# A change to a kernel

A Trainium2 kernel in Tile. Each change is traced through the code before it is run; then its result is given, and at the end why.

## The inputs

From the reference program:

~~~python
D_MODEL = 1024
BATCH = 1
SEQ = 1024
DEPTH = 1
CHUNK = 64
P_DIM = 256
SB_HEAD_DIM = 64
SB_WIDTH = 3 * D_MODEL // 8
SB_HEADS = SB_WIDTH // SB_HEAD_DIM
SB_QBLOCK = 128
ML_HEADS = 4
ML_WIDTH = 3 * D_MODEL // 8
ML_HEAD_DIM = ML_WIDTH // ML_HEADS
CONV_K = 4
SGU_WIDTH = D_MODEL - SB_WIDTH - ML_WIDTH
SGU_GROUPS = 4
SGU_GROUP_DIM = SGU_WIDTH // SGU_GROUPS
SGU_BLOCK = 128
IN_SPLITS = (SB_WIDTH, SB_WIDTH, SB_WIDTH, ML_WIDTH, ML_WIDTH, ML_WIDTH, ML_WIDTH, ML_HEADS, ML_HEADS, SGU_WIDTH, SGU_WIDTH)
N_IN = 3 * SB_WIDTH + 4 * ML_WIDTH + 2 * ML_HEADS + 2 * SGU_WIDTH
N_GROUPS = 4
EXPERTS_PER_GROUP = 8
N_EXPERTS = N_GROUPS * EXPERTS_PER_GROUP
TOP_K = 2
D_EXPERT = D_MODEL // 4
MOE_BLOCK = 512
EPS = 1e-6
kernel_name = "hymba_style_sb_mlstm_gmlp_hmoe_ple"
F32 = jnp.float32
~~~

The reference program's inputs, by name, type and shape:

~~~text
x: float32 [1, 1024, 1024]
p: float32 [1, 1, 1024, 256]
norm1_g: float32 [1, 1024]
w_in: float32 [1, 1024, 3208]
conv_w: float32 [1, 4, 768]
conv_b: float32 [1, 768]
igate_b: float32 [1, 4]
fgate_b: float32 [1, 4]
mnorm_g: float32 [1, 384]
sb_out_g: float32 [1, 384]
sgu_ln_g: float32 [1, 256]
sgu_ln_b: float32 [1, 256]
sgu_w: float32 [1, 4, 128, 128]
sgu_b: float32 [1, 4, 128]
sgu_out_g: float32 [1, 256]
w_out: float32 [1, 1024, 1024]
norm2_g: float32 [1, 1024]
router_gw: float32 [1, 1024, 4]
router_gb: float32 [1, 4]
router_ew: float32 [1, 1024, 32]
router_eb: float32 [1, 32]
w_gate: float32 [1, 32, 1024, 256]
w_up: float32 [1, 32, 1024, 256]
w_down: float32 [1, 32, 256, 1024]
ple_norm_g: float32 [1, 1024]
ple_gate_w: float32 [1, 1024, 1024]
ple_proj_w: float32 [1, 256, 1024]
final_g: float32 [1024]
~~~

## The kernel

This version passes the check below. Parts that the changes do not touch are left out, as marked.

~~~python
import math
from contextlib import ExitStack
import concourse.bass as bass
import concourse.tile as tile
from concourse import mybir
from concourse.bass import ds
from concourse.masks import make_identity
from concourse._compat import with_exitstack
F32 = mybir.dt.float32
F16 = mybir.dt.float16
I32 = mybir.dt.int32
AF = mybir.ActivationFunctionType
OP = mybir.AluOpType
AX = mybir.AxisListType
PSUM = bass.MemoryType.PSUM
DRAM = bass.MemoryType.DRAM
P = 128
S = 1024
D = 1024
NT = S // P
KT = D // P
EPS = 1e-6
SW = 64.0
ISW = 1.0 / SW
HA = 6
DA = 64
WA = HA * DA
HM = 4
DM = 96
WM = HM * DM
WU = 256
NG = 4
CQA, CKA, CVA = 0, 384, 768
CQB, CKB, CVB, COB = 1152, 1536, 1920, 2304
CUC = 2696
NE = 32
EPG = 8
DE = 256
# ... lines 39 to 41 left out
NB = WM + 8
# ... lines 43 to 45 left out
def hybrid_kernel(ctx, tc, x, p, norm1_g, w_in, conv_w, conv_b, igate_b, fgate_b, mnorm_g, sb_out_g,
                  sgu_ln_g, sgu_ln_b, sgu_w, sgu_b, sgu_out_g, w_out, norm2_g,
                  router_gw, router_gb, router_ew, router_eb, w_gate, w_up, w_down,
                  ple_norm_g, ple_gate_w, ple_proj_w, final_g, out, dbg=None, stop=99):
    nc = tc.nc
    dbg = dbg or {}
    def pool(c, name, bufs=1, side="left", space=None):
        kw = {"space": space} if space is not None else {"side": side, "reuse_waits": "tile"}
        return c.enter_context(tc.tile_pool(name=name, bufs=bufs, **kw))
    const = pool(ctx, "const")
    dram = pool(ctx, "dram", space=DRAM)
    ps = pool(ctx, "ps", 1, space=PSUM)
    small = pool(ctx, "small", 4)
    jk = const.tile([P, D], F16, name="jk")
    turn = {}
    def bank(which, name, dt=F32, n=512):
        i = turn.get(which, 0)
        turn[which] = i + 1
        b = which[i % len(which)]
        return ps.tile([P, n], dt, tag="b" + b, name=name)
# ... lines 66 to 68 left out
    def rows(src, n):
        return bass.AP(tensor=src.tensor, offset=src.offset, ap=[[0, P], [1, n]])
    def rsq(ms, n, cnt, name, tag):
        a = small.tile([P, n], F32, name=name + "a", tag=tag + "a")
        nc.vector.tensor_scalar(a, ms, 1.0 / cnt, EPS, op0=OP.mult, op1=OP.add)
        r = small.tile([P, n], F32, name=name + "r", tag=tag + "r")
        nc.gpsimd.tensor_tensor(r, a, nhalf[:, :n], op=OP.pow)
        return r
    def rnorm(src, n, name, tag):
        ms = small.tile([P, 1], F32, name=name, tag=tag + "m")
        nc.scalar.activation(jk[:, :n], src, AF.Square, accum_out=ms)
        return rsq(ms, 1, n, name, tag)
    def split(hi, lo, src, scale):
        nc.scalar.activation(hi, src, AF.Copy, scale=scale)
        nc.vector.scalar_tensor_tensor(lo, src, scale, hi, op0=OP.mult, op1=OP.subtract)
# ... lines 84 to 87 left out
    nc.scalar.preload_act_table_set("natural_log_exp_and_others")
    nhalf = const.tile([P, 8], F32, name="nhalf")
    nc.vector.memset(nhalf, -0.5)
    ident = const.tile([P, P], F32, name="ident")
    make_identity(nc, ident)
    identh = const.tile([P, P], F16, name="identh")
    nc.vector.tensor_copy(identh, ident)
    negm = const.tile([P, P], F16, name="negm")
    nc.vector.memset(negm, 0.0)
    nc.gpsimd.affine_select(negm, negm, pattern=[[-1, P]], compare_op=OP.is_gt, fill=-60000.0,
                            base=0, channel_multiplier=1)
    wmask = const.tile([P, P], F32, name="wmask")
    nc.vector.memset(wmask, 0.0)
    nc.gpsimd.affine_select(wmask, wmask, pattern=[[1, P]], compare_op=OP.is_ge, fill=-1e30,
                            base=0, channel_multiplier=-1)
    tri = const.tile([P, P], F16, name="tri")
    nc.vector.memset(tri, 1.0)
    nc.gpsimd.affine_select(tri, tri, pattern=[[1, P]], compare_op=OP.is_gt, fill=0.0,
                            base=0, channel_multiplier=-1)
    ones = const.tile([P, P], F16, name="ones")
    nc.vector.memset(ones, 1.0)
# ... lines 109 to 123 stand in the diff
    tab = dram.tile([S * NE, 4], I32, name="tab")
    ys = dram.tile([2 * S, D], F32, name="ys")
    cL = ExitStack()
    hp = pool(cL, "hT")
    hTh = hp.tile([P, KT, S], F16, name="hTh")
    hTl = hp.tile([P, KT, S], F16, name="hTl")
    wp = pool(cL, "wp", 2)
    ev = pool(cL, "ev", 2)
    def load_w(name, cols):
        n = sum(c[1] for c in cols)
        wh = wp.tile([P, KT, NB], F16, name=name + "h", tag="wh")
        wl = wp.tile([P, KT, NB], F16, name=name + "l", tag="wl")
        parts = []
        for k0 in range(0, KT, 2):
            st = wp.tile([P, 2, NB], F32, name=f"{name}s{k0}", tag="wst", bufs=3)
            o = 0
            for c0, cn in cols:
                nc.sync.dma_start(st[:, :, o:o + cn],
                                  w_in[0, k0 * P:(k0 + 2) * P, c0:c0 + cn].rearrange("(k q) n -> q k n", q=P))
                o += cn
            parts.append((wh[:, k0:k0 + 2, :n], wl[:, k0:k0 + 2, :n], st[:, :, :n]))
        return wh, wl, parts
    def split_w(W):
        lo = lambda h, l, st: nc.vector.scalar_tensor_tensor(l, st, SW, h, op0=OP.mult, op1=OP.subtract)
        for n, (h, l, st) in enumerate(W[2]):
            if n:
                lo(*W[2][n - 1])
# ... lines 151 to 170 stand in the diff
    cA = ExitStack()
    vp = pool(cA, "vp", 1, "right")
# ... lines 173 to 247 stand in the diff
        sl = slice(half * 512, half * 512 + 512)
        if qp is not None:
            for q, R in ((0, A), (1, B)):
                nc.scalar.activation(QH[R, q, sl], qp[R], AF.Copy, scale=ISW)
            for q, R in ((0, A), (1, B)):
                nc.vector.scalar_tensor_tensor(QL[R, q, sl], qp[R], ISW, QH[R, q, sl], op0=OP.mult, op1=OP.subtract)
            yield
            for T in (QH, QL):
                nc.sync.dma_start(T[B, 0, sl], T[A, 0, sl])
                nc.sync.dma_start(T[A, 1, sl], T[B, 1, sl])
        else:
            for q, R in ((0, A), (1, B)):
                nc.scalar.activation(KS[R, q, sl], kp[R], AF.Copy, scale=ISW)
# ... lines 261 to 272 stand in the diff
        mv = u2.tile([P, NG, 2], F32, name=f"mv{i}", tag="mv")
        for g in range(NG):
            nc.vector.bn_stats(st[:, g], vt[:, g])
            nc.vector.bn_aggr(mv[:, g], st[:, g])
        r = rsq(mv[:, :, 1], NG, 1.0, f"rs{i}", "sv")
        yield
        vn = u2.tile([P, NG, 64], F32, name=f"vn{i}", tag="vn")
        for g in range(NG):
            nc.vector.tensor_scalar(vn[:, g], vt[:, g], mv[:, g, 0:1], r[:, g:g + 1], op0=OP.subtract, op1=OP.mult)
        vf = vn.rearrange("p g d -> p (g d)")
        nc.gpsimd.tensor_tensor(vf, vf, lgb[:, 0], op=OP.mult)
        nc.gpsimd.tensor_tensor(vf, vf, lgb[:, 1], op=OP.add)
        yield
        pm = bank("012", f"pm{i}")
        for g in range(NG):
            nc.tensor.matmul(pm[:, g * 64:(g + 1) * 64], swT[:, g], vn[:, g], start=True, stop=True)
        yield
        yc = u2.tile([P, WU], F32, name=f"yc{i}", tag="yc")
        for g in range(NG):
            gs = slice(g * 64, g * 64 + 64)
            nc.vector.scalar_tensor_tensor(yc[:, gs], pm[:, gs], vec[:, 46 + g:47 + g], u[:, gs],
                                           op0=OP.add, op1=OP.mult)
        yield
        r = rnorm(yc, WU, f"ru{i}", "su")
        yield
# ... lines 298 to 303 stand in the diff
            if n % 2 == 0 and n < 2 * NT:
                live.append(sgu(n // 2))
            for g in list(live):
# ... lines 307 to 316 stand in the diff
        nc.scalar.activation(zr, zr, AF.Ln, bias=one1)
        nc.scalar.activation(zr, zr, AF.Exp, scale=-1.0)
# ... lines 319 to 324 stand in the diff
    def vb_out(pz, t):
        zr = ev.tile([P, HM, DM + 1], F32, name=f"zvb{t}", tag="zr", bufs=3)
        nc.gpsimd.memset(zr[:, :, DM:], 1.0)
        nc.scalar.activation(zr[:, :, :DM], pz[:, :WM].rearrange("p (h d) -> p h d", h=HM), AF.Copy, scale=ISW)
        yield
        nc.sync.dma_start(zvb[t * P:(t + 1) * P, :], zr.rearrange("p h d -> p (h d)"))
    def proj_vb(W):
        for t in range(NT):
            yield projN(f"pvb{t}", W, WM, t), lambda pz: vb_out(pz, t)
    cxs = {}
    def conv_out(pz, jj, half):
        if half == 0:
            cxs[jj] = ev.tile([P, S + 3], F32, name=f"cx{jj}", tag="cx")
            nc.gpsimd.memset(cxs[jj][:, 0:3], 0.0)
        cx_ = cxs[jj]
        nc.scalar.activation(cx_[:, 3 + half * 512:3 + half * 512 + 512], pz, AF.Copy, scale=ISW)
        if half == 0:
            return
        yield
        ca = ev.tile([P, S], F32, name=f"ca{jj}", tag="ca")
        cw = lambda tp: vec[:, 16 + 6 * tp + jj:17 + 6 * tp + jj]
        nc.vector.tensor_scalar(ca, cx_[:, 3:], cw(3), vec[:, 40 + jj:41 + jj], op0=OP.mult, op1=OP.add)
        nc.vector.scalar_tensor_tensor(ca, cx_[:, 2:2 + S], cw(2), ca, op0=OP.mult, op1=OP.add)
        yield
        for tp in (1, 0):
            nc.vector.scalar_tensor_tensor(ca, cx_[:, tp:tp + S], cw(tp), ca, op0=OP.mult, op1=OP.add)
        sg = cx_[:, 0:S]
        nc.vector.tensor_scalar(sg, ca, -1.0, ZCLAMP, op0=OP.mult, op1=OP.min)
        yield
        nc.scalar.activation(sg, sg, AF.Exp)
        nc.scalar.activation(sg, sg, AF.Ln, bias=one1)
        yield
        nc.scalar.activation(sg, sg, AF.Exp, scale=-1.0)
        nc.gpsimd.tensor_tensor(ca, ca, sg, op=OP.mult)
        nc.sync.dma_start(zqk[jj * P:(jj + 1) * P, :], ca)
    def proj_conv(b, W):
        for j in range(3):
            for half in range(2):
# ... lines 363 to 426 stand in the diff
        def scores(self):
            QH, QL, KS = QKS[self.h // 2]
            h, i, n, q = self.h, self.i, self.n, self.h % 2
            tsl = slice(i * P, i * P + P)
            self.z = []
            for s0 in range(0, n, 512):
                m = min(512, n - s0)
                pz = bank("34", f"z{h}{i}{s0}")
                nc.tensor.matmul(pz[:, :m], QH[:, q, tsl], KS[:, q, s0:s0 + m], start=True, stop=False)
                last = s0 + m == n
                nc.tensor.matmul(pz[:, :m], QL[:, q, tsl], KS[:, q, s0:s0 + m], start=False, stop=not last)
                if last:
                    nc.tensor.matmul(pz[:, m - P:m], identh, negm, start=False, stop=True)
                self.z.append((s0, m, pz))
        def clamp(self):
            self.w = 512 if self.n <= 512 else S
            self.zc = at.tile([P, self.w], F32, name=f"zc{self.h}{self.i}", tag=f"zc{self.w}")
            for s0, m, pz in self.z:
                nc.vector.tensor_scalar(self.zc[:, s0:s0 + m], pz[:, :m], 0.125, ZCLAMP, op0=OP.mult, op1=OP.min)
        def softplus(self):
            self.sp = at.tile([P, self.w], F32, name=f"sp{self.h}{self.i}", tag=f"sp{self.w}", bufs=1)
            nc.scalar.activation(self.sp[:, :self.n], self.zc[:, :self.n], AF.Exp)
            nc.scalar.activation(self.sp[:, :self.n], self.sp[:, :self.n], AF.Ln, bias=one1)
        def sums(self):
            n, sp = self.n, self.sp[:, :self.n]
            nc.vector.tensor_tensor_scan(sp[:, ::-1], one1.to_broadcast([P, n]), sp[:, ::-1],
                                         0.0, op0=OP.mult, op1=OP.add)
            nc.gpsimd.tensor_tensor(self.zc[:, :n], self.zc[:, :n], sp, op=OP.subtract)
        def weights(self):
            nc.scalar.activation(self.zc[:, :self.n], self.zc[:, :self.n], AF.Exp)
        def turned(self):
            h, i = self.h, self.i
            self.t = []
            for s0 in range(0, i + 1, 4):
                m = min(4, i + 1 - s0)
                pt = bank("56", f"at{h}{i}{s0}")
                for b in range(m):
                    nc.tensor.transpose(pt[:, b * P:(b + 1) * P], self.zc[:, (s0 + b) * P:(s0 + b + 1) * P], ident)
                self.t.append((m, pt))
        def high(self):
            self.a = []
            for s, (m, pt) in enumerate(self.t):
                ah = at.tile([P, 512], F16, name=f"ah{self.h}{self.i}{s}", tag="ah", bufs=3)
                nc.scalar.activation(ah[:, :m * P], pt[:, :m * P], AF.Copy)
                self.a.append(ah)
        def low(self):
            for s, (m, pt) in enumerate(self.t):
                al = at.tile([P, 512], F16, name=f"al{self.h}{self.i}{s}", tag="al", bufs=3)
                nc.vector.tensor_tensor(al[:, :m * P], pt[:, :m * P], self.a[s][:, :m * P], op=OP.subtract)
                self.a[s] = [(self.a[s][:, b * P:(b + 1) * P], al[:, b * P:(b + 1) * P]) for b in range(m)]
        def values(self):
            self.pa = bank("7", f"av{self.h}{self.i}")[:, :P].rearrange("p (l d) -> p l d", l=2)
            for sb, (ah, al) in enumerate(sum(self.a, [])):
                nc.tensor.matmul(self.pa.rearrange("p l d -> p (l d)"), ah,
                                 V[:, sb, self.h].rearrange("p l d -> p (l d)"), start=(sb == 0), stop=False)
                nc.tensor.matmul(self.pa[:, 0, :], al, V[:, sb, self.h, 0, :], start=False, stop=(sb == self.i))
        def finish(self):
            h, i = self.h, self.i
            nc.vector.tensor_reduce(ya[:, i, h * DA:(h + 1) * DA], self.pa.rearrange("p l d -> p d l"),
                                    axis=AX.X, op=OP.add)
            if h == HA - 1:
                side.append(self.norm())
        def norm(self):
            i = self.i
            r = rnorm(ya[:, i], WA, f"ra{i}", "na")
# ... lines 492 to 502 stand in the diff
        W = load_w(*jobs[0][:2])
        for _ in split_w(W):
            pass
        nxt = None
        def run(groups, first):
            for g, (mms, then) in enumerate(groups):
                for pz in mms:
                    if pz is not None:
                        fresh.append(then(pz))
# ... lines 512 to 520 stand in the diff
            yield from run(groups, 0 if nxt else -1)
# ... lines 522 to 534 stand in the diff
            if 0 <= s < NS:
                for f in fns:
                    getattr(steps[s], f)()
        for s in range(NS + LAG):
            for g in fresh:
                if next(g, side) is not side:
                    side.append(g)
            fresh.clear()
            stage(s - 1, "clamp")
            stage(s - 7, "finish")
            stage(s - 5, "high")
            stage(s - 3, "weights")
            stage(s - 1, "softplus")
            stage(s - 2, "sums")
            stage(s - 5, "low")
            advance()
            want = min(NJ, int(NJ * (s + 1) / (NS + LAG - 2)))
            if done < want:
                next(todo)
                done += 1
            stage(s - 6, "values")
            while done < want:
                next(todo)
# ... lines 558 to 560 left out
        while side:
            advance()
    cA.close()
    cO = ExitStack()
    op_ = pool(cO, "op", 1, "right")
    woh = op_.tile([P, KT, D], F16, name="woh")
    wol = op_.tile([P, KT, D], F16, name="wol")
    for k0 in range(0, KT, 2):
        st = op_.tile([P, 2, D], F32, name=f"wos{k0}", tag="wos")
        nc.sync.dma_start(st, w_out[0, k0 * P:(k0 + 2) * P, :].rearrange("(k q) n -> q k n", q=P))
        split(woh[:, k0:k0 + 2], wol[:, k0:k0 + 2], st, SW)
# ... lines 572 to 600 left out
    def route(t, lt):
# ... lines 602 to 608 left out
        nc.scalar.activation(gx, gx, AF.Exp, accum_out=gs)
# ... lines 610 to 626 left out
        Mh = sm(NE, "Mh", F16)
        nc.vector.tensor_tensor(Mh, M[0], M[1], op=OP.add)
        pp_ = bank("2", f"ppos{t}")[:, :NE]
        nc.tensor.matmul(pp_, tri, Mh, start=True, stop=False)
        nc.tensor.matmul(pp_, ones, Macc, start=False, stop=True)
        nc.vector.tensor_tensor(Macc, Macc, Mh, op=OP.add)
        dx = sm(1, "dx")
        nc.vector.tensor_tensor(dx, mx[:, 1:2], mx[:, 0:1], op=OP.subtract)
        nc.scalar.activation(dx, dx, AF.Exp)
        dn = sm(1, "den")
        nc.vector.scalar_tensor_tensor(dn, dx, 1.0, gs, op0=OP.add, op1=OP.mult)
        nc.vector.reciprocal(dn, dn)
        nc.vector.tensor_scalar(vf32[:, t, 0, 2:3], dn, ISW, None, op0=OP.mult)
        nc.vector.scalar_tensor_tensor(vf32[:, t, 1, 2:3], dx, ISW, dn, op0=OP.mult, op1=OP.mult)
        slot = sm(NE, "slot")
        nc.vector.scalar_tensor_tensor(slot, pp_, float(NE), ei, op0=OP.mult, op1=OP.add)
        sf = sm(2, "sf")
        for k in range(2):
            nc.vector.scalar_tensor_tensor(M[k], M[k], 1.0, slot, op0=OP.mult, op1=OP.mult, accum_out=sf[:, k:k + 1])
        si = sm(2, "si", I32)
        nc.vector.tensor_copy(si, sf)
        for k in range(2):
            s_ = nc.gpsimd.indirect_dma_start(
                out=tab, out_offset=bass.IndirectOffsetOnAxis(ap=si[:, k:k + 1], axis=0),
                in_=vals[:, t, k, :], in_offset=None)
            for o in sc:
                tc.declare_no_dep(s_.ins, o.ins, reason="distinct rows")
            sc.append(s_)
    cM = ExitStack()
# ... lines 656 to 663 stand in the diff
        sl = slice(c * P, c * P + P)
        qk = m2.tile([DM, 2 * HM, P], F32, name=f"qk{c}", tag="qk")
        nc.sync.dma_start(qk, zqk.rearrange("(a c) s -> c a s", c=DM)[:, :, sl])
        va = m2.tile([P, HM, DM + 1], F32, name=f"va{c}", tag="va")
        nc.sync.dma_start(va.rearrange("p h d -> p (h d)"), zvb[sl, :])
# ... lines 669 to 677 stand in the diff
            nc.tensor.matmul(pS[:, h * P:(h + 1) * P], qk[:, HM + h], qk[:, h], start=True, stop=True)
        Pm = m2.tile([P, HM, P], F32, name=f"Pm{c}", tag="Pm")
        nc.vector.tensor_tensor(Pm, pS.rearrange("p (h t) -> p h t", t=P), WT, op=OP.mult)
        pn = bank("4", f"pn{c}")
        for h in range(HM):
            nc.tensor.matmul(pn[:, h * 97:(h + 1) * 97], Pm[:, h], va[:, h], start=True, stop=True)
        nd = m2.tile([P, HM, DM + 1], F32, name=f"nd{c}", tag="nd")
        v97 = lambda a: a[:, :HM * 97].rearrange("p (h d) -> p h d", d=97)
        if c:
# ... lines 687 to 693 stand in the diff
        if c < NT - 1:
            pk = bank("7", f"pkt{c}")
            for h in range(HM):
                nc.tensor.transpose(pk[:, h * DM:(h + 1) * DM], qk[:, HM + h], ident[:DM, :DM])
# ... lines 698 to 704 stand in the diff
            if c == 0:
# ... lines 706 to 715 stand in the diff
        hh = m2.tile([P, HM, DM], F32, name=f"hh{c}", tag="hh")
        nc.vector.tensor_tensor(hh, nd[:, :, 0:DM], bc(rd, DM), op=OP.mult)
        tap("hb_raw", lambda d: d[c * P:(c + 1) * P, :].rearrange("q (h d) -> q h d", d=DM), hh)
        ms = small.tile([P, HM], F32, name=f"msm{c}", tag="ms4")
        jk = m2.tile([P, HM, DM], F32, name=f"jkm{c}", tag="jkm")
        nc.gpsimd.tensor_tensor(jk, hh, hh, op=OP.mult)
        nc.vector.tensor_reduce(ms, jk, axis=AX.X, op=OP.add)
        r = rsq(ms, HM, DM, f"rm{c}", "nm")
        nc.vector.tensor_tensor(hh, hh, bc(r, DM), op=OP.mult)
        hf = hh.rearrange("p h d -> p (h d)")
        nc.vector.tensor_tensor(hf, hf, sg, op=OP.mult)
        return hf
    KMAP = (0, 1, 2, 6, 3, 4, 5, 7)
    def out_proj(t, yb):
        sl = slice(t * P, t * P + P)
        yc = o2.tile([P, WU], F32, name=f"ycl{t}", tag="ycl")
        nc.sync.dma_start(yc, zyc[sl, :])
        tap("y", lambda d: d[sl, WA:WA + WM], yb)
        yT = o2.tile([P, 2, KT, P], F16, name=f"yT{t}", tag="yT")
        for a, y in enumerate((ya[:, t], yb)):
            pt = bank("7", f"yt{t}{a}")
            for b in range(3):
                nc.tensor.transpose(pt[:, b * P:(b + 1) * P], y[:, b * P:(b + 1) * P], ident)
            nc.tensor.transpose(pt[:, 3 * P:], yc[:, a * P:(a + 1) * P], ident)
            split(yT[:, 0, 4 * a:4 * a + 4], yT[:, 1, 4 * a:4 * a + 4], pt.rearrange("p (k t) -> p k t", t=P), 1.0)
        xt = o2.tile([P, D], F32, name=f"xr{t}", tag="xr")
        nc.sync.dma_start(xt, x[0, sl, :])
        h2 = o2.tile([P, D], F32, name=f"h2{t}", tag="h2")
        for nh in range(2):
            ns = slice(nh * 512, nh * 512 + 512)
            po = bank("01", f"po{t}{nh}")
            for j, k in enumerate(KMAP):
                mm3(po, (yT[:, 0, j], yT[:, 1, j]), (woh[:, k, ns], wol[:, k, ns]), j == 0, j == KT - 1)
            nc.vector.scalar_tensor_tensor(h2[:, ns], po, ISW, xt[:, ns], op0=OP.mult, op1=OP.add)
        nc.sync.dma_start(h2s[sl, :], h2)
        tap("h2", lambda d: d[sl, :], h2)
        r = rnorm(h2, D, f"ro{t}", "no")
        nc.vector.scalar_tensor_tensor(xt, h2, r, g2, op0=OP.mult, op1=OP.mult)
        hl = o2.tile([P, 2, D], F16, name=f"hl{t}", tag="hl")
# ... lines 755 to 758 left out
        for a in range(2):
            pt = bank("2", f"h2t{t}{a}", F16, 1024)
# ... lines 761 to 771 left out
        nc.vector.scalar_tensor_tensor(lt, ls, ISW, rb, op0=OP.mult, op1=OP.add)
# ... lines 773 to 792 left out
    def expert(e, wg, wu, wd, tb, xg, wst, wx):
        tbf = tb.bitcast(F32)
        gw = [wx.tile([P, KT, 2 * DE], F16, name=f"g{a}{e}", tag=f"g{a}") for a in "hl"]
        dw = [wx.tile([P, 2, D], F16, name=f"d{a}{e}", tag=f"d{a}") for a in "hl"]
        for a, w in enumerate((wg, wu)):
            st = wst.tile([P, KT, DE], F32, name=f"gst{e}{a}", tag="wst")
            nc.sync.dma_start(st, w.rearrange("(k q) n -> q k n", q=P))
            split(gw[0][:, :, a * DE:(a + 1) * DE], gw[1][:, :, a * DE:(a + 1) * DE], st, SW)
        st = wst.tile([P, 2, D], F32, name=f"dst{e}", tag="wst")
# ... lines 802 to 808 left out
        for a in range(2):
            pt = bank("01", f"xt{e}{a}", F16, 1024)
# ... lines 811 to 841 left out
    with ExitStack() as cp:
        pj = pool(cp, "pj", 2, "right")
        pw = [pj.tile([P, 2, D], F16, name=f"pj{a}", bufs=1) for a in "hl"]
        st = wst.tile([P, 2, D], F32, name="pjs", tag="wst")
        nc.sync.dma_start(st, ple_proj_w[0].rearrange("(k q) n -> q k n", q=P))
        split(pw[0], pw[1], st, SW)
        for t in range(NT):
            sl = slice(t * P, t * P + P)
# ... lines 850 to 879 left out
    for k0 in range(0, KT, 2):
        st = wst.tile([P, 2, D], F32, name=f"pgs{k0}", tag="wst")
# ... lines 882 to 903 left out
    for t in range(NT):
        sl = slice(t * P, t * P + P)
# ... lines 906 to 918 left out
        for k0 in range(0, KT, 4):
            pt = bank("01", f"h3t{t}{k0}")
# ... lines 921 to 943 left out
def kernel(**inputs):
# ... lines 945 to 951 left out
    for name in _INS:
        a = _np.ascontiguousarray(inputs[name])
        arrays[f"in_{name}_dram"] = a
        args.append(nc.dram_tensor(f"in_{name}_dram", a.shape, _mybir.dt.from_np(a.dtype), kind="ExternalInput").ap())
    for i, (shape, dtype) in enumerate(_OUTS):
        dt = _mybir.dt.from_np(_np.dtype(dtype))
        args.append(nc.dram_tensor(f"out_{i}_dram", shape, dt, kind="ExternalOutput").ap())
# ... lines 959 to 963 left out
~~~

## The check

Each version is built for the chip and then run in the instruction-level simulator with its race detector on. The run must end, and the outputs must be finite and agree with the reference within bounds. A version can fail by a data race, a semaphore race, a deadlock, NaN or inf, wrong values, a read of memory that it has not written, or a refusal by the build. The simulator fills memory that was never written with NaN and refuses most reads of bytes that still belong to an earlier tile. Tile gives a tile its slot at its first write; tiles of one tag take their slots in the order in which the code first writes them, while other ready work may be reordered; a deadlock over slots is found when the kernel is built.

## Change 1, to the kernel above

~~~diff
--- before.py
+++ after.py
@@ -109,15 +109,15 @@
     one1 = const.tile([P, 1], F32, name="one1")
     nc.vector.memset(one1, 1.0)
     gy = const.tile([P, D], F32, name="gy")
-    COLS = const.tile([P, NT, P], F32, name="COLS")
-    gates = const.tile([P, NT, 8], F32, name="gates")
+    COLS = const.tile([P, 4, NT, HM], F32, name="COLS")
+    gates = const.tile([P, 2, NT, HM], F32, name="gates")
     vec = const.tile([P, 64], F32, name="vec")
     zqk = dram.tile([2 * WM, S], F32, name="zqk")
     zvb = dram.tile([S, HM * (DM + 1)], F32, name="zvb")
     zob = dram.tile([S, WM], F32, name="zob")
     zyc = dram.tile([S, WU], F32, name="zyc")
-    mxd = dram.tile([HM, S], F32, name="mxd")
-    dcd = dram.tile([HM, NT], F32, name="dcd")
+    mxd = dram.tile([NT * HM, P], F32, name="mxd")
+    dcd = dram.tile([NT * HM, 1], F32, name="dcd")
     hn2s = dram.tile([S, 2 * D], F16, name="hn2s")
     h2s = dram.tile([S, D], F32, name="h2s")
     pps = dram.tile([S, D], F32, name="pps")
@@ -151,20 +151,20 @@
             nc.scalar.activation(h, st, AF.Copy, scale=SW)
             yield
         lo(*W[2][-1])
-    def proj(name, m, n, ops):
+    def proj(name, m, n, ops, halves=True):
         pz = bank("012", name)
         for k in range(KT):
             a, w = ops(k)
             mm3(pz[:m, :n], a, w, k == 0, k == KT - 1)
-            if k == KT // 2 - 1:
+            if halves and k == KT // 2 - 1:
                 yield None
         yield pz
     def projT(name, W, c0, m, half):
         sl = slice(half * 512, half * 512 + 512)
         return proj(name, m, 512, lambda k: ([w[:, k, c0:c0 + m] for w in W[:2]], (hTh[:, k, sl], hTl[:, k, sl])))
-    def projN(name, W, n, t):
+    def projN(name, W, n, t, halves=True):
         sl = slice(t * P, t * P + P)
-        return proj(name, P, n, lambda k: ((hTh[:, k, sl], hTl[:, k, sl]), [w[:, k, :n] for w in W[:2]]))
+        return proj(name, P, n, lambda k: ((hTh[:, k, sl], hTl[:, k, sl]), [w[:, k, :n] for w in W[:2]]), halves)
     cR = ExitStack()
     yap = pool(cR, "yap", 1, "right")
     ya = yap.tile([P, NT, WA], F32, name="ya")
@@ -173,75 +173,8 @@
     V = vp.tile([P, NT, HA, 2, DA], F16, name="V")
     lgb = vp.tile([P, 2, WU], F32, name="lgb")
     swT = vp.tile([P, NG, P], F32, name="swT")
-    big = pool(cA, "big", 1, "right")
-    uv = big.tile([P, 8 + 4 * S], F32, name="uv", tag="big")[:, 8:].rearrange("p (t c n) -> p t c n", t=NT, c=2)
-    with ExitStack() as cx:
-        xp = pool(cx, "xp", 3, "right")
-        g1 = xp.tile([P, D], F32, name="g1", bufs=1)
-        vrow = xp.tile([64, P], F32, name="vrow", bufs=1)
-        nc.vector.memset(vrow, 0.0)
-        wu = [xp.tile([P, KT, 2 * WU], F16, name=f"wu{a}", bufs=1) for a in "hl"]
-        for t in range(NT):
-            sl = slice(t * P, t * P + P)
-            xt = xp.tile([P, D], F32, name=f"x{t}", tag="x")
-            nc.sync.dma_start(xt, x[0, sl, :])
-            if t == 0:
-                nc.scalar.dma_start(g1, rows(norm1_g, D))
-                WV = load_w("wv", [(CVA, WA)])
-                for _ in split_w(WV):
-                    pass
-            if t == 1:
-                for k0 in (0, 4):
-                    st = xp.tile([P, 4, 2 * WU], F32, name=f"wus{k0}", tag="wus", bufs=2)
-                    nc.sync.dma_start(st, w_in[0, k0 * P:(k0 + 4) * P, CUC:].rearrange("(k q) n -> q k n", q=P))
-                    split(wu[0][:, k0:k0 + 4], wu[1][:, k0:k0 + 4], st, SW)
-            r = rnorm(xt, D, f"r1_{t}", "n1")
-            nc.vector.scalar_tensor_tensor(xt, xt, r, g1, op0=OP.mult, op1=OP.mult)
-            for k0 in (0, 4):
-                pt = bank("56", f"pt{t}{k0}")
-                for k in range(4):
-                    nc.tensor.transpose(pt[:, k * P:(k + 1) * P], xt[:, (k0 + k) * P:(k0 + k + 1) * P], ident)
-                split(hTh[:, k0:k0 + 4, sl], hTl[:, k0:k0 + 4, sl], pt.rearrange("p (k t) -> p k t", t=P), 1.0)
-            *_, pz = projN(f"pv{t}", WV, WA, t)
-            src = pz[:, :WA].rearrange("p (h d) -> p h d", d=DA)
-            split(V[:, t, :, 0, :], V[:, t, :, 1, :], src, ISW)
-            if t:
-                up_to = t if t < NT - 1 else NT
-                for u in range(t - 1, up_to):
-                    *_, pz = projN(f"puv{u}", wu, 2 * WU, u)
-                    nc.scalar.activation(uv[:, u].rearrange("p c n -> p (c n)"), pz, AF.Copy, scale=ISW)
-        W0 = load_w("w0", [(CQA, P), (CKA, P)])
-        for _ in split_w(W0):
-            pass
-        nc.scalar.dma_start(vrow[8:16], ple_norm_g[0].rearrange("(k c) -> k c", c=P))
-        nc.scalar.dma_start(vrow[16:40], conv_w[0].rearrange("j (k c) -> (j k) c", c=P))
-        nc.scalar.dma_start(vrow[40:46], conv_b[0].rearrange("(k c) -> k c", c=P))
-        nc.scalar.dma_start(vrow[46:50], sgu_b[0])
-        for src, o, n in ((sb_out_g, 0, WA), (mnorm_g, WA, WM), (sgu_out_g, WA + WM, WU)):
-            nc.gpsimd.dma_start(gy[:, o:o + n], rows(src, n))
-        pv = bank("56", "pvec")
-        nc.tensor.transpose(pv[:, :64], vrow, ident[:64, :64])
-        nc.vector.tensor_copy(vec, pv[:, :64])
-        nc.gpsimd.dma_start(lgb[:, 0], rows(sgu_ln_g, WU))
-        nc.gpsimd.dma_start(lgb[:, 1], rows(sgu_ln_b, WU))
-        sw = xp.tile([P, NG, P], F32, name="sw", bufs=1)
-        nc.sync.dma_start(sw, sgu_w[0].rearrange("g t s -> t g s"))
-        nc.vector.memset(sw[0:64, :, 64:128], 0.0)
-        pt = bank("56", "psw")
-        for g in range(NG):
-            nc.tensor.transpose(pt[:, g * P:(g + 1) * P], sw[:, g, :], ident)
-        nc.vector.tensor_copy(swT, pt.rearrange("p (g t) -> p g t", t=P))
-        nc.scalar.activation(uv, uv, AF.Gelu_apprx_tanh)
-        tc.keep_in_program_order(nc.scalar.preload_act_table_set("natural_log_exp_and_others"))
+    uv = vp.tile([P, NT, 2, WU], F32, name="uv")
     qkp = pool(cA, "qkp", 2, "right")
-    at = pool(cA, "at", 2, "right")
-    u2 = pool(cA, "u2", 3, "right")
-    side = []
-    fresh = []
-    def advance():
-        for g in list(side):
-            if next(g, side) is side:
-                side.remove(g)
     def qk_out(QK, qp, kp, half):
         QH, QL, KS = QK
         A, B = slice(0, 64), slice(64, 128)
@@ -261,12 +194,72 @@
             for q, R, O in ((0, A, B), (1, B, A)):
                 nc.vector.scalar_tensor_tensor(KS[O, q, sl], kp[R], ISW, KS[R, q, sl],
                                                op0=OP.mult, op1=OP.subtract)
-    def proj_qk(j, W, QK):
-        for half in range(2):
+    def proj_qk(j, W, QK, *halves):
+        for half in halves:
             yield projT(f"pq{j}{half}", W, 0, P, half), lambda pz: qk_out(QK, pz, None, half)
             yield projT(f"pk{j}{half}", W, P, P, half), lambda pz: qk_out(QK, None, pz, half)
     def qk_tiles(j):
         return [qkp.tile([P, 2, S], F16, name=f"{n}{j}", tag=n) for n in ("QH", "QL", "KS")]
+    QKS = [qk_tiles(0)]
+    with ExitStack() as cx:
+        xp = pool(cx, "xp", 3, "right")
+        g1 = xp.tile([P, D], F32, name="g1", bufs=1)
+        vrow = xp.tile([64, P], F32, name="vrow", bufs=1)
+        nc.vector.memset(vrow, 0.0)
+        for t in range(NT):
+            sl = slice(t * P, t * P + P)
+            xt = xp.tile([P, D], F32, name=f"x{t}", tag="x")
+            nc.sync.dma_start(xt, x[0, sl, :])
+            if t == 0:
+                nc.scalar.dma_start(g1, rows(norm1_g, D))
+                WV = load_w("wv", [(CVA, WA)])
+                for _ in split_w(WV):
+                    pass
+            if t == 1:
+                W0 = load_w("w0", [(CQA, P), (CKA, P)])
+                for _ in split_w(W0):
+                    pass
+            r = rnorm(xt, D, f"r1_{t}", "n1")
+            nc.vector.scalar_tensor_tensor(xt, xt, r, g1, op0=OP.mult, op1=OP.mult)
+            for k0 in (0, 4):
+                pt = bank("56", f"pt{t}{k0}")
+                for k in range(4):
+                    nc.tensor.transpose(pt[:, k * P:(k + 1) * P], xt[:, (k0 + k) * P:(k0 + k + 1) * P], ident)
+                split(hTh[:, k0:k0 + 4, sl], hTl[:, k0:k0 + 4, sl], pt.rearrange("p (k t) -> p k t", t=P), 1.0)
+            *_, pz = projN(f"pv{t}", WV, WA, t)
+            src = pz[:, :WA].rearrange("p (h d) -> p h d", d=DA)
+            split(V[:, t, :, 0, :], V[:, t, :, 1, :], src, ISW)
+            if t % 4 == 3:
+                for mms, then in proj_qk(0, W0, QKS[0], t // 4):
+                    *_, pz = mms
+                    for _ in then(pz):
+                        pass
+        nc.scalar.dma_start(vrow[8:16], ple_norm_g[0].rearrange("(k c) -> k c", c=P))
+        nc.scalar.dma_start(vrow[16:40], conv_w[0].rearrange("j (k c) -> (j k) c", c=P))
+        nc.scalar.dma_start(vrow[40:46], conv_b[0].rearrange("(k c) -> k c", c=P))
+        nc.scalar.dma_start(vrow[46:50], sgu_b[0])
+        for src, o, n in ((sb_out_g, 0, WA), (mnorm_g, WA, WM), (sgu_out_g, WA + WM, WU)):
+            nc.gpsimd.dma_start(gy[:, o:o + n], rows(src, n))
+        pv = bank("56", "pvec")
+        nc.tensor.transpose(pv[:, :64], vrow, ident[:64, :64])
+        nc.vector.tensor_copy(vec, pv[:, :64])
+        nc.gpsimd.dma_start(lgb[:, 0], rows(sgu_ln_g, WU))
+        nc.gpsimd.dma_start(lgb[:, 1], rows(sgu_ln_b, WU))
+        sw = xp.tile([P, NG, P], F32, name="sw", bufs=1)
+        nc.sync.dma_start(sw, sgu_w[0].rearrange("g t s -> t g s"))
+        nc.vector.memset(sw[0:64, :, 64:128], 0.0)
+        pt = bank("56", "psw")
+        for g in range(NG):
+            nc.tensor.transpose(pt[:, g * P:(g + 1) * P], sw[:, g, :], ident)
+        nc.vector.tensor_copy(swT, pt.rearrange("p (g t) -> p g t", t=P))
+    at = pool(cA, "at", 2, "right")
+    u2 = pool(cA, "u2", 3, "right")
+    side = []
+    fresh = []
+    def advance():
+        for g in list(side):
+            if next(g, side) is side:
+                side.remove(g)
     def sgu(i):
         u, vt = uv[:, i, 0], uv[:, i, 1].rearrange("p (g d) -> p g d", g=NG)
         st = u2.tile([P, NG, 6], F32, name=f"st{i}", tag="st")
@@ -298,6 +291,16 @@
         nc.vector.scalar_tensor_tensor(yc, yc, r, gy[:, WA + WM:], op0=OP.mult, op1=OP.mult)
         nc.sync.dma_start(zyc[i * P:(i + 1) * P, :], yc)
         tap("y", lambda d: d[i * P:(i + 1) * P, WA + WM:], yc)
+    def uv_out(pz, a, t):
+        nc.scalar.activation(uv[:, t, a], pz[:, :WU], AF.Copy, scale=ISW)
+        yield
+        if a and t == NT - 1:
+            nc.scalar.activation(uv, uv, AF.Gelu_apprx_tanh)
+            nc.scalar.preload_act_table_set("natural_log_exp_and_others")
+            side.append(sgu_all())
+    def proj_uv(a, W):
+        for t in range(NT):
+            yield projN(f"puv{a}{t}", W, WU, t, False), lambda pz: uv_out(pz, a, t)
     def sgu_all():
         live = []
         for n in range(2 * NT + 8):
@@ -307,10 +310,9 @@
                 if next(g, side) is side:
                     live.remove(g)
             yield
-        side.append(gate_rows())
     def ob_out(pz, t):
         zr = ev.tile([P, HM * (DM + 1)], F32, name=f"zob{t}", tag="zr", bufs=3)[:, :WM]
-        nc.vector.tensor_scalar(gates[:, t, :], pz[:, WM:WM + 8], ISW, None, op0=OP.mult)
+        nc.vector.tensor_scalar(gates[:, :, t], pz[:, WM:WM + 8].rearrange("p (q h) -> p q h", q=2), ISW, None, op0=OP.mult)
         nc.vector.tensor_scalar(zr, pz[:, :WM], -ISW, ZCLAMP, op0=OP.mult, op1=OP.min)
         yield
         nc.scalar.activation(zr, zr, AF.Exp)
@@ -319,6 +321,8 @@
         yield
         nc.gpsimd.tensor_tensor(zr, zr, gy[:, WA:WA + WM], op=OP.mult)
         nc.sync.dma_start(zob[t * P:(t + 1) * P, :], zr)
+        if t == NT - 1:
+            side.append(gate_rows())
     def proj_ob(W):
         for t in range(NT):
             yield projN(f"pob{t}", W, WM + 8, t), lambda pz: ob_out(pz, t)
@@ -363,64 +367,60 @@
                 yield (projT(f"pc{3 * b + j}{half}", W, j * P, P, half),
                        lambda pz: conv_out(pz, 3 * b + j, half))
     def gate_rows():
-        gr = big.tile([P, 8 + 4 * S], F32, name="gr", tag="big")
-        gb = small.tile([HM, 3], F32, name="gb", bufs=1)
-        nc.sync.dma_start(gb[:, 0:1], igate_b.rearrange("o h -> h o"))
-        nc.sync.dma_start(gb[:, 1:2], fgate_b.rearrange("o h -> h o"))
+        R = NT * HM
+        gr = vp.tile([R, 8, P], F32, name="gr")
+        li, lf, ga, m0, nm, e1, e2, e3 = (gr[:, n] for n in range(8))
+        gb = vp.tile([R, 4], F32, name="gb")
+        for n, b in ((0, igate_b), (1, fgate_b)):
+            nc.sync.dma_start(gb[:, n:n + 1], bass.AP(tensor=b.tensor, offset=b.offset, ap=[[0, NT], [1, HM], [1, 1]]))
         nc.vector.memset(gb[:, 2:3], 0.5 * math.log(DM))
-        row = lambda n: gr[:, 8 + n * S:8 + (n + 1) * S]
-        ROWS = row(1).rearrange("p (c l) -> p c l", l=P)
-        nc.gpsimd.memset(ROWS, 0.0)
-        g3 = ROWS[0:4]
-        li, lf, ga = row(1)[0:4], row(2)[0:4], row(3)[0:4]
-        mm = gr[0:4, 7:8 + S]
-        nc.gpsimd.memset(mm[:, 0:1], 0.0)
-        for q, dst in ((0, li), (1, lf)):
-            for half in range(2):
-                pt = bank("012", f"g{q}{half}")
-                for t4 in range(4):
-                    nc.tensor.transpose(pt[:HM, t4 * P:(t4 + 1) * P],
-                                        gates[:, half * 4 + t4, q * HM:(q + 1) * HM], ident)
-                yield
-                nc.vector.tensor_scalar(dst[:, half * 512:half * 512 + 512], pt[:HM], gb[:, q:q + 1], None, op0=OP.add)
+        mi = vp.tile([1, 2 * R + HM], F32, name="mi")
+        nc.vector.memset(mi[:, 0:HM], 0.0)
+        pt = bank("012", "grt")
+        for q in range(2):
+            nc.tensor.transpose(pt[:R, q * P:(q + 1) * P], gates[:, q].rearrange("p t h -> p (t h)"), ident)
+        yield
+        nc.vector.tensor_scalar(li, pt[:R, 0:P], gb[:, 0:1], None, op0=OP.add)
+        nc.vector.tensor_scalar(lf, pt[:R, P:2 * P], gb[:, 1:2], None, op0=OP.add)
         nc.vector.tensor_scalar(ga, lf, -1.0, None, op0=OP.mult)
         nc.vector.tensor_tensor(ga, lf, ga, op=OP.min)
         yield
         nc.scalar.activation(ga, ga, AF.Exp)
-        nc.scalar.activation(ga, ga, AF.Ln, bias=one1[:HM])
+        nc.scalar.activation(ga, ga, AF.Ln, bias=one1[:R])
         yield
         nc.vector.scalar_tensor_tensor(lf, lf, 0.0, ga, op0=OP.min, op1=OP.subtract)
-        nc.vector.tensor_tensor_scan(mm[:, 1:], lf, li, 0.0, op0=OP.add, op1=OP.max)
-        yield
-        for c in range(NT):
-            sl = slice(c * P, c * P + P)
-            nc.vector.tensor_tensor_scan(ga[:, sl], one1[:HM].to_broadcast([HM, P]), lf[:, sl], 0.0,
-                                         op0=OP.mult, op1=OP.add)
-        r3 = lambda a: a.rearrange("p (c l) -> p c l", l=P)
-        nc.vector.tensor_tensor(g3, g3, r3(ga), op=OP.subtract)
-        yield
-        nmx = r3(lf)
-        nc.vector.tensor_tensor(nmx, r3(ga), r3(mm[:, 1:]), op=OP.subtract)
-        nc.sync.dma_start(mxd, nmx.rearrange("p c l -> p (c l)"))
-        ti = r3(ga)
-        nc.vector.tensor_tensor(ti, g3, nmx[:, :, P - 1:P].to_broadcast([HM, NT, P]), op=OP.add)
-        yield
-        nc.scalar.activation(ROWS[32:36], ti, AF.Exp)
-        yield
-        nc.vector.tensor_tensor(ti, nmx, r3(mm[:, 0:S])[:, :, 0:1].to_broadcast([HM, NT, P]), op=OP.add)
-        yield
-        nc.scalar.activation(ti, ti, AF.Exp)
-        yield
-        nc.vector.tensor_copy(ROWS[64:68], ti)
-        nc.sync.dma_start(dcd, ti[:, :, P - 1])
-        nc.scalar.activation(ROWS[96:100], r3(mm[:, 1:]), AF.Exp, scale=-1.0, bias=gb[:, 2:3])
-        yield
-        for c0 in (0, 4):
-            pt = bank("012", f"rc{c0}")
-            for c in range(4):
-                nc.tensor.transpose(pt[:, c * P:(c + 1) * P], ROWS[:, c0 + c, :], ident)
-            yield
-            nc.vector.tensor_copy(COLS[:, c0:c0 + 4], pt.rearrange("p (c l) -> p c l", l=P))
+        nc.vector.tensor_tensor_scan(m0, lf, li, -1e30, op0=OP.add, op1=OP.max)
+        nc.vector.tensor_tensor_scan(ga, one1[:R].to_broadcast([R, P]), lf, 0.0, op0=OP.mult, op1=OP.add)
+        yield
+        pt = bank("012", "gre")
+        nc.tensor.transpose(pt[0:1, 0:R], ga[:, P - 1:P], ident[:R, :R])
+        nc.tensor.transpose(pt[0:1, R:2 * R], m0[:, P - 1:P], ident[:R, :R])
+        yield
+        be = mi[:, HM + R:2 * R + HM]
+        nc.vector.tensor_copy(be, pt[0:1, 0:R])
+        for h in range(HM):
+            nc.vector.tensor_tensor_scan(mi[:, HM + h:HM + R:HM], be[:, h::HM], pt[0:1, R + h:2 * R:HM], 0.0,
+                                         op0=OP.add, op1=OP.max)
+        yield
+        pt = bank("012", "grm")
+        nc.tensor.matmul(pt[:R, 0:1], mi[:, 0:R], one1[0:1], start=True, stop=True)
+        yield
+        nc.vector.tensor_copy(gb[:, 3:4], pt[:R, 0:1])
+        nc.vector.scalar_tensor_tensor(m0, ga, gb[:, 3:4], m0, op0=OP.add, op1=OP.max)
+        nc.vector.tensor_tensor(nm, ga, m0, op=OP.subtract)
+        nc.sync.dma_start(mxd, nm)
+        nc.vector.tensor_tensor(li, li, ga, op=OP.subtract)
+        yield
+        nc.scalar.activation(e1, li, AF.Exp, bias=nm[:, P - 1:P])
+        nc.scalar.activation(e2, nm, AF.Exp, bias=gb[:, 3:4])
+        nc.sync.dma_start(dcd, e2[:, P - 1:P])
+        nc.scalar.activation(e3, m0, AF.Exp, scale=-1.0, bias=gb[:, 2:3])
+        yield
+        pt = bank("012", "grc")
+        for n, e in enumerate((li, e1, e2, e3)):
+            nc.tensor.transpose(pt[:, n * R:(n + 1) * R], e, ident[:R, :R])
+        yield
+        nc.vector.tensor_copy(COLS, pt[:, :4 * R].rearrange("p (n c h) -> p n c h", n=4, h=HM))
     class Step:
         def __init__(self, h, i):
             self.h, self.i, self.n = h, i, (i + 1) * P
@@ -492,11 +492,12 @@
             yield
             nc.vector.scalar_tensor_tensor(ya[:, i], ya[:, i], r, gy[:, 0:WA], op0=OP.mult, op1=OP.mult)
             tap("y", lambda d: d[i * P:(i + 1) * P, 0:WA], ya[:, i])
-    QKS = [qk_tiles(0)]
     def projections():
-        jobs = (("w1", [(CQA + P, P), (CKA + P, P)], lambda W: proj_qk(1, W, QKS[1])),
+        jobs = (("w1", [(CQA + P, P), (CKA + P, P)], lambda W: proj_qk(1, W, QKS[1], 0, 1)),
+                ("wu0", [(CUC, WU)], lambda W: proj_uv(0, W)),
+                ("wu1", [(CUC + WU, WU)], lambda W: proj_uv(1, W)),
+                ("w2", [(CQA + 2 * P, P), (CKA + 2 * P, P)], lambda W: proj_qk(2, W, QKS[2], 0, 1)),
                 ("wob", [(COB, WM + 8)], proj_ob),
-                ("w2", [(CQA + 2 * P, P), (CKA + 2 * P, P)], lambda W: proj_qk(2, W, QKS[2])),
                 ("wc0", [(CQB, WM)], lambda W: proj_conv(0, W)),
                 ("wc1", [(CKB, WM)], lambda W: proj_conv(1, W)),
                 ("wvb", [(CVB, WM)], proj_vb))
@@ -512,9 +513,8 @@
                     yield
                 if g == first:
                     side.append(split_w(nxt))
-        yield from run(proj_qk(0, W0, QKS[0]), -1)
         for n, job in enumerate(jobs):
-            if n in (0, 2):
+            if n in (0, 3):
                 QKS.append(qk_tiles(len(QKS)))
             groups = job[2](W)
             nxt = load_w(*jobs[n + 1][:2]) if n + 1 < len(jobs) else None
@@ -522,13 +522,7 @@
             W = nxt
     with tc.manual_schedule(engines=FOUR):
         todo = projections()
-        for n in range(8):
-            next(todo)
-            side += fresh
-            fresh.clear()
-            advance()
-        side.append(sgu_all())
-        NJ, NS, LAG = 72, HA * NT, 8
+        NJ, NS, LAG = 88, HA * NT, 8
         steps = [Step(h, i) for h in range(HA) for i in (0, 7, 1, 6, 2, 5, 3, 4)]
         done = 0
         def stage(s, *fns):
@@ -656,8 +650,8 @@
     mp = pool(cM, "mp", 1, "right")
     m2 = pool(cM, "m2", 2, "right")
     o2 = pool(cM, "o2", 2, "right")
-    DC = mp.tile([DM, HM, NT], F32, name="DC")
-    nc.sync.dma_start(DC, bass.AP(tensor=dcd.tensor, offset=dcd.offset, ap=[[0, DM], [1, HM * NT]]).rearrange("p (h s) -> p h s", s=NT))
+    DC = mp.tile([DM, NT, HM], F32, name="DC")
+    nc.sync.dma_start(DC, bass.AP(tensor=dcd.tensor, offset=dcd.offset, ap=[[0, DM], [1, HM * NT]]).rearrange("p (s h) -> p s h", h=HM))
     Cst = mp.tile([DM, HM, DM + 1], F32, name="Cst")
     bc = lambda a, n: a.unsqueeze(2).to_broadcast([P, HM, n])
     def mlstm(c):
@@ -669,9 +663,9 @@
         sg = m2.tile([P, WM], F32, name=f"sg{c}", tag="sg")
         nc.sync.dma_start(sg, zob[sl, :])
         WT = m2.tile([P, HM, P], F32, name=f"WT{c}", tag="WT")
-        nc.sync.dma_start(WT, bass.AP(tensor=mxd.tensor, offset=mxd.offset + c * P, ap=[[0, P], [S, HM], [1, P]]))
+        nc.sync.dma_start(WT, bass.AP(tensor=mxd.tensor, offset=mxd.offset + c * HM * P, ap=[[0, P], [P, HM], [1, P]]))
         for h in range(HM):
-            nc.vector.scalar_tensor_tensor(WT[:, h], WT[:, h], COLS[:, c, h:h + 1], wmask, op0=OP.add, op1=OP.min)
+            nc.vector.scalar_tensor_tensor(WT[:, h], WT[:, h], COLS[:, 0, c, h:h + 1], wmask, op0=OP.add, op1=OP.min)
         nc.scalar.activation(WT, WT, AF.Exp)
         pS = bank("3", f"pS{c}")
         for h in range(HM):
@@ -687,7 +681,7 @@
             pi = bank("5", f"pi{c}")
             for h in range(HM):
                 nc.tensor.matmul(pi[:, h * 97:(h + 1) * 97], qk[:, h], Cst[:, h], start=True, stop=True)
-            nc.vector.tensor_tensor(nd, v97(pi), bc(COLS[:, c, 64:68], DM + 1), op=OP.mult)
+            nc.vector.tensor_tensor(nd, v97(pi), bc(COLS[:, 2, c], DM + 1), op=OP.mult)
             nc.vector.tensor_tensor(nd, nd, v97(pn), op=OP.add)
         else:
             nc.vector.tensor_copy(nd, v97(pn))
@@ -698,7 +692,7 @@
             kt = m2.tile([P, HM * DM], F32, name=f"kt{c}", tag="kt")
             nc.scalar.activation(kt, pk[:, :HM * DM], AF.Copy)
             vw = m2.tile([P, HM, DM + 1], F32, name=f"vw{c}", tag="vw")
-            nc.gpsimd.tensor_tensor(vw, va, bc(COLS[:, c, 32:36], DM + 1), op=OP.mult)
+            nc.gpsimd.tensor_tensor(vw, va, bc(COLS[:, 1, c], DM + 1), op=OP.mult)
             pc = bank("6", f"pcs{c}")
             for h in range(HM):
                 nc.tensor.matmul(pc[:DM, h * 97:(h + 1) * 97], kt[:, h * DM:(h + 1) * DM], vw[:, h], start=True, stop=True)
@@ -706,10 +700,10 @@
                 nc.vector.tensor_copy(Cst, v97(pc[:DM]))
             else:
                 for h in range(HM):
-                    nc.vector.scalar_tensor_tensor(Cst[:, h], Cst[:, h], DC[:, h, c:c + 1], pc[:DM, h * 97:(h + 1) * 97],
+                    nc.vector.scalar_tensor_tensor(Cst[:, h], Cst[:, h], DC[:, c, h:h + 1], pc[:DM, h * 97:(h + 1) * 97],
                                                    op0=OP.mult, op1=OP.add)
         dn = small.tile([P, HM], F32, name=f"dn{c}", tag="dn")
-        nc.vector.scalar_tensor_tensor(dn, nd[:, :, DM], -1.0, COLS[:, c, 96:100], op0=OP.mult, op1=OP.max)
+        nc.vector.scalar_tensor_tensor(dn, nd[:, :, DM], -1.0, COLS[:, 3, c], op0=OP.mult, op1=OP.max)
         nc.vector.tensor_tensor(dn, dn, nd[:, :, DM], op=OP.max)
         rd = small.tile([P, HM], F32, name=f"rd{c}", tag="rd")
         nc.vector.reciprocal(rd, dn)
~~~

### Trace

1. Hunks in order.
- Constants: `COLS` becomes [P,4,NT,HM], `gates` [P,2,NT,HM], `mxd` [32,128], `dcd` [32,1].
- `proj`/`projN` gain `halves`. With False a group yields only `pz`, after all eight k.
- Prologue: the `big` pool goes and `uv` moves to `vp`. The u/v projection leaves the prologue; projection of head pair 0 enters it at t=3 and t=7. `W0` is loaded at t=1, and `at`/`u2` open later.
- `uv_out`, `proj_uv`: banks 0,1,2, tile `uv`; Gelu and `sgu_all` start after the last block.
- `gate_rows` is started from `ob_out` and rewritten on 32 rows, with tiles `gr`, `gb`, `mi` and banks 0,1,2.
- Jobs: w1, wu0, wu1, w2, wob, wc0, wc1, wvb. `QKS.append` at n in (0, 3). `NJ` goes 72 to 88, and the eight leading `next(todo)` go.
- `DC`, `WT`, `vw`, `nd`, `dn` take the new layouts.

2. Unit count. A group with halves gives two yields in `run`, one for None and one for pz; a group without gives one. New jobs: 8+8+8+8+16+12+12+16 = 88, equal to `NJ`. The old list without pair 0 gave 8+16+8+12+12+16 = 72. The constant agrees.

3. Prologue pair 0. At t=3, `proj_qk(0, W0, QKS[0], 0)` reads hTh columns 0..511, written by t=0..3; at t=7 it reads columns 512..1023. W0 is split at t=1. `*_, pz = mms` drains the generator and `for _ in then(pz)` drains `qk_out`. The `wh` tag has two slots, WV and W0. The next load, w1, takes WV's slot after pv7. Closed.

4. Gate arithmetic. `gates[:, q]` is [128,32] contiguous, row index 4c+h after the transpose. The local scan starts at -1e30: max(lf-1e30, li) = li, finite. `mi` has 68 columns: zeros in 0..3, chunk-end values at 4+4c+h, and `be` in 36..67. For h=3 the output slice 7:36:4 has 8 elements, and `pt[0:1, 35:64:4]` has 8. The K=1 matmul of `mi[:, 0:32]` with `one1[0:1]` puts the end value of chunk c-1 on row 4c+h. `m0 = max(ga + prev, m0)` is the whole-sequence maximum. Each vector instruction has at most one PSUM tensor input, as the Trainium skill's PSUM page requires: the chunk scan has `be` in SBUF and `pt` in PSUM. Closed.

5. Consumers. COLS sections 0..3 are li-ga, e1, e2, e3, which replace the old column groups 0, 32, 64, 96. `mxd` at `c * HM * P` with steps [P,HM],[1,P] reads rows 4c..4c+3. `DC` read as (s h) matches `dcd` row 4c+h. Closed.

6. Bias load. The destination `gb[:, n:n+1]` is [32,1] and the source AP is [8,4,1]. Element counts match and the order is 4c+h. Whether the builder asks for equal ranks is not printed and the Trainium skill does not say. A small risk of refusal stays.

7. QKS[2] slot. It takes QKS[0]'s slot, last read by the scores of step 15. Its first write follows unit 26. int(88*16/54) = 26, so unit 26 runs at s=15, and `qk_out` starts at the top of s=16. The scores line is left out, but clamp is `s - 1`, so scores of step 15 must be out before clamp at s=16. `stage(s - 1, "clamp")` stands after the fresh loop, so the exact position lies in the unseen line; a scores call at stage s precedes the write. Closed on that reading.

8. Weight splitting against the first use of the weights. `split_w` on a load of four parts works thus per `next`:
- 1: h0.
- 2: lo0, h1.
- 3: lo1, h2.
- 4: lo2, h3.
- 5: lo3 (`lo(*W[2][-1])`).

So five calls are needed before `wl[:, 6:8]` is written. Does the faster pace leave five?

`side.append(split_w(nxt))` runs when `run` resumes after group 0's last yield. For w1, with two units per group, that is during unit 3. The first wu0 matmuls are unit 9. Unit U runs at the first s where int(88*(s+1)/54) >= U:
- s=0: 1.
- s=1: 3, so units 2 and 3 run, and the append comes after this trip's `advance()`.
- s=2: 4. s=3: 6. s=4: 8.
- s=5: 9, so unit 9 runs, after this trip's `advance()`.

Advances seen by the split are those at s=2,3,4,5: four. After the fourth, h3 exists and lo3 does not.

9. Does unit 9 read lo3? wu0 goes through `projN(..., False)`: the test `if halves and k == KT // 2 - 1` never yields, so unit 9 issues `mm3` for k=0..7. The operand is `[w[:, k, :n] for w in W[:2]]`, where `W[1]` is wl. At k=6 and k=7 this names `wl[:, 6:8, :256]`, unwritten so far in program order. The body of `mm3` is left out, but it is handed both halves of both operands for a split product.

10. Could an unseen advance repair the count? The loop is printed except for 558 to 560. Line 558 must be the `done += 1` of the `while`. The two remaining stage methods with no printed call are `scores` and `turned`, at different offsets, which fills 559 and 560. The old schedule gives a check: w1 there appended at unit 3, trip s+1=ceil(2.25)=3; wob's unit 9 was at s+1=7 and unit 10 at s+1=8. Four advances preceded unit 9, which read only k=0..3, and five preceded unit 10, which read k=4..7. The old pace met five exactly; the new one has a faster pace and no half split, so the margin is gone.

11. The other short jobs. wu0 to wu1: append at unit 10 (s+1=7), need at unit 17 (s+1=11), four advances again and again all k at once. wu1 to w2: append at unit 18 (s+1=12), k=4..7 needed at unit 26 (s+1=16), four advances. w2 to wob: append at unit 27 (s+1=17), unit 34 at s+1=21, four as well. The same shortage recurs.

12. What the read meets. wu0's wl shares tag `wl`, two slots, and gets W0's slot once w1 holds WV's. At unit 9 parts 0..2 are written under the new tile; `wl[:, 6:8]` still holds W0's low halves. Tile draws dependencies from accesses in traced order, so the later lo3 write becomes a write after the read, ordered behind it. It is therefore an ordered read of bytes still belonging to the earlier tile, not a race. The simulator refuses that read before any values are compared.

13. Weighing. The read in steps 8 to 12 happens on every schedule, because it is fixed by program order, and very early at s=5. The bias-load shape in step 6 is only a possible build refusal. The gate rewrite, layouts and unit count hold. Forecast: the run stops on a read of `wl` bytes of wu0 that nothing has written under that tile.

Verdict before the run: it reads memory that it has not written, or goes out of bounds (chance of passing: 10 in 100).

### Result

The version deadlocked.

~~~text
DeadlockException: Deadlock detected!
Tile cx5_3972 (needed by I-3973, InstMemset from kernel.py::342) is waiting for a slot of tag 'cx' of pool 'ev' (bufs=2); all of that tag's slots are held by cx3_3685, cx4_3823.
Tile at444_4026 (needed by I-4027, InstMatmult from kernel.py::464) is waiting for a slot of tag 'b6' of pool 'ps' (bufs=1); all of that tag's slots are held by at430_3963.
If the tiles on a line above must be live at the same time, raise bufs= for their tag or give some of them another tag.
  line 953, in kernel: with _tile.TileContext(nc) as tc:
~~~

## Trying a fix

The first line gives the root: Pool's memset of cx5 waits for cx3, whose last users were traced later. Group cx3 half 1 ends at unit 64, s=39, so conv_out starts at s=40 and reads cx3 last in the advance of s=43. cx5 half 0 ends at unit 70, s=42, and memsets at the top of s=43, ahead of the Pool product reading cx3. NJ=88 shrinks those six units to 54*6/88=3.7 trips; at 72 they took 4.5. The at444 and at430 line likely follows, ACT being stuck behind cx5. conv_out must finish one trip sooner; dropping its last yield needs no space. Steps 8 to 11 name another slip of the same pace: split_w gets four advances and needs five, so its last part must join the fourth.

~~~diff
--- before.py
+++ after.py
@@ -150,5 +150,6 @@
                 lo(*W[2][n - 1])
             nc.scalar.activation(h, st, AF.Copy, scale=SW)
-            yield
+            if n < len(W[2]) - 1:
+                yield
         lo(*W[2][-1])
     def proj(name, m, n, ops, halves=True):
@@ -358,5 +359,4 @@
         nc.scalar.activation(sg, sg, AF.Exp)
         nc.scalar.activation(sg, sg, AF.Ln, bias=one1)
-        yield
         nc.scalar.activation(sg, sg, AF.Exp, scale=-1.0)
         nc.gpsimd.tensor_tensor(ca, ca, sg, op=OP.mult)
~~~

cx3 is now last used in the advance of s=42, before the cx5 memset at s=43; the other cx pairs lie two trips apart. Neither edit adds a tile or a bank. What remains is the gate arithmetic, never yet run, and the left-out lines behind the bank and QKS order; both look sound, so a pass is likely. Chance of passing: 85 in 100.

The patched version passed the check.

The pass bears out the slot cycle and the gate arithmetic; the version was not run on a chip. The patch cures the fault for the check and gives up one trip's spacing in `conv_out` and one in `split_w`. "conv_out must finish one trip sooner" is too strong: a third `cx` slot would also break the cycle, if it fits. The `split_w` hunk was not tested alone, and that its reads include the low parts rests on `mm3`, left out.

## Why change 1 failed

The rule that decides the case comes from the code and the message: in a fixed engine order, a tile's first write must not stand ahead of the last use that frees its slot where that use would have to wait for it, on the same engine or through a chain of waits. The old kernel had the same `conv_out` lines, but its `NJ = 72` put the last use of cx3 in s=39 and the first write of cx5 in s=41, two trips later.

The same pace reaches the weight splits, and its rule is that a part must be written before the first product that reads it in program order. No run showed that fault by itself.

On a chip. The build stops while the instructions are being ordered, so no program exists and nothing reaches a chip.

The trace in hindsight. No step visited `conv_out`. Step 2 settled `NJ` as a unit count and left unasked what the faster pace, 88/54 against 72/54 units per trip, does to slots of two-buffer tags. Step 7 worked out that pace for the slot of `QKS[2]` and steps 8 to 11 for the weight splits, but no step did so for tag `cx`, although printed lines suffice for it.

Step 13's "the run stops on a read of `wl` bytes" ranked a simulator fault first without checking that the build completes; a slot deadlock is found earlier. The split count itself recounts correctly: four advances, where the fifth writes lo3. That fault was not run. The patched version writes lo3 in the fourth advance, so its pass agrees with the count but does not prove it.

To carry over. When a change alters how many units of work fall in each trip of a hand-ordered schedule, recount for every rotating tag the trip of the next first write against the trip of the last use that frees the slot, including which comes first within one trip.
